# A change to a kernel

A Trainium2 kernel in raw Bass. Each change is traced through the code before it is run; then its result is given, and at the end why.

## The inputs

From the reference program:

~~~python
D_MODEL = 1024
BATCH = 1
SEQ = 1024
DEPTH = 1
DEC_BATCH = 1
DEC_SEQ = 512
PAST_LEN = 128
HEAD_DIM = 64
DIFF_HEADS = 4
DIFF_QK_DIM = HEAD_DIM
DIFF_V_DIM = 2 * HEAD_DIM
GQA_HEADS = 8
GQA_KV_HEADS = 2
GQA_GROUP = GQA_HEADS // GQA_KV_HEADS
DIFF_WIDTH = DIFF_HEADS * DIFF_V_DIM
GQA_WIDTH = GQA_HEADS * HEAD_DIM
MIX_WIDTH = DIFF_WIDTH + GQA_WIDTH
COL_SIZES = (DIFF_HEADS * 2 * DIFF_QK_DIM,
             DIFF_HEADS * 2 * DIFF_QK_DIM,
             DIFF_HEADS * DIFF_V_DIM,
             GQA_HEADS * HEAD_DIM,
             GQA_KV_HEADS * HEAD_DIM,
             GQA_KV_HEADS * HEAD_DIM)
IN_COLS = sum(COL_SIZES)
SPLITS = [int(v) for v in np.cumsum(COL_SIZES)[:-1]]
ROPE_THETA = 500000.0
PARTIAL_ROPE_DIM = HEAD_DIM // 4
AXIAL_THETA = 10000.0
GRID_W = 64
Q_BLOCK = 128
N_MEM = 256
XATTN_HEADS = 4
XATTN_HEAD_DIM = D_MODEL // XATTN_HEADS
D_FF = 2816
CONV_WIDTH = 3
EPS = 1e-6
kernel_name = "hybrid_diff_gqa2d_memxattn_convffn_encoder"
def setup_inputs(seed: int = 0) -> dict:
    key = jax.random.key(seed)
    ks = jax.random.split(key, 26)
    f32 = jnp.float32
    def nrm(k, shape, scale):
        return jax.random.normal(k, shape, f32) * scale
    def gain(k, shape):
        return 1.0 + 0.02 * jax.random.normal(k, shape, f32)
    L = DEPTH
    return {
        "x_prompt": nrm(ks[0], (BATCH, SEQ, D_MODEL), 1.0),
        "x_sample": nrm(ks[1], (DEC_BATCH, DEC_SEQ, D_MODEL), 1.0),
        "mem_prompt": nrm(ks[2], (BATCH, N_MEM, D_MODEL), 1.0),
        "mem_sample": nrm(ks[3], (DEC_BATCH, N_MEM, D_MODEL), 1.0),
        "norm_mix_g": gain(ks[4], (L, D_MODEL)),
        "w_in": nrm(ks[5], (L, D_MODEL, IN_COLS), D_MODEL ** -0.5),
        "lambda_q1": nrm(ks[6], (L, DIFF_QK_DIM), 0.1),
        "lambda_k1": nrm(ks[7], (L, DIFF_QK_DIM), 0.1),
        "lambda_q2": nrm(ks[8], (L, DIFF_QK_DIM), 0.1),
        "lambda_k2": nrm(ks[9], (L, DIFF_QK_DIM), 0.1),
        "diff_subln_g": gain(ks[10], (L, DIFF_V_DIM)),
        "gqa_q_norm_g": gain(ks[11], (L, HEAD_DIM)),
        "gqa_k_norm_g": gain(ks[12], (L, HEAD_DIM)),
        "w_out": nrm(ks[13], (L, MIX_WIDTH, D_MODEL), MIX_WIDTH ** -0.5),
        "norm_xattn_g": gain(ks[14], (L, D_MODEL)),
        "norm_mem_g": gain(ks[15], (L, D_MODEL)),
        "w_xq": nrm(ks[16], (L, D_MODEL, D_MODEL), D_MODEL ** -0.5),
        "w_xkv": nrm(ks[17], (L, D_MODEL, 2 * D_MODEL), D_MODEL ** -0.5),
        "w_xo": nrm(ks[18], (L, D_MODEL, D_MODEL), D_MODEL ** -0.5),
        "norm_ffn_g": gain(ks[19], (L, D_MODEL)),
        "w_up": nrm(ks[20], (L, D_MODEL, 2 * D_FF), D_MODEL ** -0.5),
        "conv_w": nrm(ks[21], (L, CONV_WIDTH, 2 * D_FF), 0.5),
        "conv_b": nrm(ks[22], (L, 2 * D_FF), 0.02),
        "w_down": nrm(ks[23], (L, D_FF, D_MODEL), D_FF ** -0.5),
        "final_norm_g": gain(ks[24], (D_MODEL,)),
    }
def setup_inputs(seed=0):
    import zlib
    import numpy as np
    out = dict(_drawn_inputs(seed))
    spreads = {}
    factors = {'norm_mix_g': 2.926,
     'lambda_q1': 3.896,
     'lambda_k2': 8.0,
     'diff_subln_g': 4.718,
     'gqa_q_norm_g': 8.0,
     'gqa_k_norm_g': 8.0,
     'norm_xattn_g': 8.0,
     'norm_mem_g': 8.0,
     'norm_ffn_g': 5.308,
     'conv_b': 4.883,
     'final_norm_g': 2.858}
    for name, (base, spread) in spreads.items():
        noise = np.random.default_rng([zlib.crc32(name.encode()), seed]).standard_normal(out[name].shape)
        drawn = base * np.exp(spread * noise) if base else spread * noise
        out[name] = __import__('jax').numpy.asarray(drawn.astype(out[name].dtype))
    for name, factor in factors.items():
        out[name] = (out[name] * factor).astype(out[name].dtype)
    return out
~~~

## The kernel

This version passes the check below. Parts that the changes do not touch are left out, as marked.

~~~python
import itertools
import math
from collections import deque, namedtuple
from contextlib import ExitStack
import numpy as np
import concourse.bass as bass
from concourse import mybir
F32 = mybir.dt.float32
F32R = mybir.dt.float32r
ALU = mybir.AluOpType
ACT = mybir.ActivationFunctionType
AX = mybir.AxisListType
P = 128
D = 1024
KT = D // P
# ... lines 16 to 19 left out
N_MEM = 256
MEM_TOK = 2 * N_MEM
MT = MEM_TOK // P
HD = 64
DIFF_HEADS = 4
GQA_HEADS = 8
GQA_GROUPS = 2
X_HEADS = 4
# ... lines 28 to 30 left out
BANK = 512
# ... lines 32 to 42 left out
def make_constants(nc, ctx, block):
    ident = ctx.enter_context(nc.sbuf_tensor("ident", [P, P], F32))
# ... lines 45 to 51 left out
        nc.gpsimd.affine_select(out=ident[:, :], in_=ident[:, :], compare_op=ALU.not_equal, fill=1.0,
                                base=0, pattern=[[-1, P]], channel_multiplier=1).then_inc(made, 1)
        pool.wait_ge(made, 3)
    return ident, half, made
UNITS = [("diff", n) for n in range(DIFF_HEADS)] + [("gqa", n) for n in range(GQA_GROUPS)]
NU = len(UNITS)
PT = SEQS[0] // P
HSLOTS, PSLOTS, COLS = 3, 6, 16
# ... lines 60 to 67 stand in the diff
    pairs, now, score, turn, tile = [], 140.0, 0, 0, 0
    bounds = []
    for u, (kind, _) in enumerate(UNITS):
        diff = kind == "diff"
        begin = now
        for seg, (t0, S) in enumerate(SEGS):
            for head in range(1 if diff else 4):
                for q in range(0, S // P, 2):
                    step = length[kind][seg] * (0.87 if u == NU - 1 else 1.0)
                    pairs.append(Pair(len(pairs), u, diff, seg, head, t0 + q * P, t0, S, S // (2 * P), score, turn, tile, now, step))
                    score += 4 if diff else 2
# ... lines 79 to 82 left out
    return pairs, bounds
HOP = {"PE": 0.4, "DVE": 0.08, "ACT": 0.08, "POOL": 0.1}
OVERLAP = {"PE": 0.0, "DVE": 0.08, "ACT": 0.1, "POOL": 0.03}
RING = {"turn": "lo", "qk_turn": "qk_lo", "sumsq": "sub_mean", "spread": "finish", "total": "mean"}
PATIENCE = {"PE": 0.03, "DVE": 0.23, "ACT": 0.36, "POOL": 0.23, "SP": 0.0}
SHIFT = {
    "dl": {"coef": -20.2, "combine": 6, "eps_r": 29.7, "exp": 3.9, "finish": 8.6, "hi": 7.7, "inverse": -50.1, "lo": 9, "max":
          19.8, "mix": 5.2, "out": 11.2, "score": 1.3, "spread": -12.7, "store": 5.4, "sub_mean": 2, "sub_rstd": 11, "sumsq":
          -72.3, "turn": -0.5},
    "ds": {"coef": -18.7, "combine": -16.4, "eps_r": -16.7, "exp": -3.3, "finish": -31.2, "hi": -6.7, "inverse": 43.7, "lo": 8.4,
          "max": -15.7, "mix": 5.1, "out": 7.2, "score": -5.6, "spread": -0.8, "store": 0.8, "sub_mean": 21.1, "sub_rstd": -38.7,
          "sumsq": -22.8, "turn": 1.8},
    "gl": {"exp": -5.7, "hi": -3.5, "inverse": -0.7, "lo": -21.9, "max": -3.2, "merge": -28.7, "mix": 1, "out": -2.2, "scale": 0.3,
          "score": -1.7, "store": 28.5, "turn": 0.4},
    "gs": {"exp": -4.8, "hi": -4, "inverse": -1.6, "lo": -1.4, "max": -4.5, "merge": -0.6, "mix": -36.7, "out": -2.9, "scale":
# ... lines 98 to 105 left out
    if kind in ("proj", "nat", "qk_turn", "qk_hi", "qk_lo", "v_split", "rope", "head_mean", "head_rstd", "head_norm", "turn_round", "rope_add"):
# ... lines 107 to 112 left out
        self.after = {}
    def put(self, engine, due, takes, kind, what, *after):
        rank = due + self.shift.get(stage_of(kind, what), {}).get(kind, 0.0) if self.shift else due
        self.steps[engine].setdefault(kind, []).append((due, rank, takes, what))
        self.after[kind, what] = (engine, [o for o in after if o])
# ... lines 118 to 169 left out
def plan(pairs, bounds):
    steps = Plan(RING, PATIENCE, OVERLAP, HOP, SHIFT)
    put = steps.put
# ... lines 173 to 178 left out
        h, part = i // 4, i % 4
# ... lines 180 to 218 left out
    for i in range(NU * NT):
# ... lines 220 to 228 left out
        for s in range(4):
            slices = [("w_split", (u, 2 * s)), ("w_split", (u, 2 * s + 1))] if t == 0 else []
            if s:
                bank = ("proj", (i, s - 1))
            elif 0 < i <= NT:
                bank = ("nat", (i - 2,)) if i >= 2 else ("mem_row_out", ())
            else:
                bank = ("nat", (i - 1,)) if i else None
# ... lines 237 to 240 left out
        done = begin + 3 * gap + 1.1
# ... lines 242 to 253 left out
        else:
            first = i == DIFF_HEADS * NT
# ... lines 256 to 281 left out
    for p in pairs:
# ... lines 283 to 286 left out
        tiles = p.unit * NT + (PT if long else NT) - 1
# ... lines 288 to 293 left out
                put("PE", b, by_seg(0.46, 0.23), "score", (p, n, qt, 0), ("qk_lo", (tiles,)), olds[0], *early)
# ... lines 295 to 302 left out
                    put("PE", b, by_seg(0.91, 0.46), "score", (p, n, qt, 0), slot, ("qk_lo", (tiles,)))
# ... lines 304 to 320 left out
        first = max(ready + 0.2, free)
        free = first + space * p.chunks + 1.05
        whole = ("combine", (p, p.score + 3)) if p.diff else ("scale", (p, p.score + 1))
        merged = None if prev is None else ("out", (prev,)) if prev.diff else ("merge", (prev,))
        for c in range(p.chunks):
            b = first + space * c
            older = (p, c - 2) if c >= 2 else (prev, prev.chunks + c - 2) if prev else None
            put("PE", b, 0.46, "turn", (p, c), whole, ("turn", (p, c - 1)) if c else None)
            put("ACT", b + 0.6, 0.6, "hi", (p, c), ("turn", (p, c)), ("mix", older) if older else None)
            put("DVE", b + 1.25, 0.69, "lo", (p, c), ("hi", (p, c)))
            put("PE", b + space + 0.05, 0.72 if p.diff else 0.5, "mix", (p, c), ("lo", (p, c)), ("mix", (p, c - 1)) if c else merged,
                ("v_split", (tiles,)), ("nat", (NT - 1,)) if p.no == 0 else None)
        b = first + space * (p.chunks + 1) + 0.3
        if p.diff:
            put("POOL", ready, 0.6, "eps_r", (p,), ("exp", (p, p.score + 2, 0)), ("sub_mean", (pairs[p.no - 2],)) if p.no >= 2 else None)
            put("ACT", b, 0.85, "out", (p,), ("mix", (p, p.chunks - 1)), ("spread", (prev,)) if prev else None)
            put("PE", b + 1.0, 0.3, "sumsq", (p,), ("out", (p,)))
            put("DVE", b + 1.6, 0.15, "sub_mean", (p,), ("sumsq", (p,)), ("eps_r", (p,)))
            put("POOL", b + 2.0, 1.4, "sub_rstd", (p,), ("sub_mean", (p,)))
            put("PE", b + 3.6, 0.5, "spread", (p,), ("sub_rstd", (p,)))
            put("DVE", b + 4.4, 0.45, "finish", (p,), ("spread", (p,)))
            put("SP", b + 5.0, 0.13, "store", (p,), ("finish", (p,)))
        else:
            put("ACT", b, 0.38, "out", (p,), ("mix", (p, p.chunks - 1)), merged)
# ... lines 345 to 347 left out
    before = [p for p in pairs if p.unit == NU - 2][-1]
    for k in range(KT):
        put("SP", begin + 2 + 3 * k, 0.5, "out_load", (k,), ("proj", (NU * NT - 1, 3)),
            ("mix", (before, before.chunks - 1)))
        for part in range(2):
            put("POOL", begin + 12 + 11 * k + 5 * part, 1.8, "out_split", (k, part), ("out_load", (k,)))
    whole = [p for p in pairs if p.unit == NU - 1 and p.seg == 0][-1]
    for t in range(EARLY):
# ... lines 356 to 361 stand in the diff
    order = plan(pairs, bounds)
    ring, entries = {}, []
    for _, kind, what in order["PE"]:
        if kind in RING:
            key = (kind, what[0] if kind in ("qk_turn", "total") else what[0].no, what[1] if kind == "turn" else 0)
            ring[key] = len(entries)
            entries.append((kind, what))
    diff_pairs = [p.no for p in pairs if p.diff]
    n_diff = len(diff_pairs)
    last_unit = [p for p in pairs if p.unit == NU - 1]
    with ExitStack() as ctx:
# ... lines 373 to 393 left out
        mixed, sq = sb("mixed", [P, 2, 2 * P]), sb("sq", [P, 2 * P])
# ... lines 395 to 421 left out
        ps_s = ctx.enter_context(nc.psum_tensor("t_scores", [P, 2, 1024], F32))
        ps_t = ctx.enter_context(nc.psum_tensor("t_turn", [P, 2, BANK], F32))
# ... lines 424 to 436 left out
        value_stored, key_stored = [sem(f"value_stored{s}") for s in range(2)], [sem(f"key_stored{s}") for s in range(2)]
# ... lines 438 to 443 left out
        pool_step, roped, v_split = sem("pool_step"), sem("roped"), sem("v_split")
        qk_turned, qkhi_done, qklo_done = sem("qk_turned"), sem("qkhi_done"), sem("qklo_done")
        score_done, max_done, exp_done = sem("score_done"), sem("max_done"), sem("exp_done")
        inv_done, coef_done, combined, scaled = sem("inv_done"), sem("coef_done"), sem("combined"), sem("scaled")
        turned, pthi_done, ptlo_done, mix_done = sem("turned"), sem("pthi_done"), sem("ptlo_done"), sem("mix_done")
        copied, sq_done, sumsq_done, sub_mean_done = sem("copied"), sem("sq_done"), sem("sumsq_done"), sem("sub_mean_done")
        eps_done, sub_rstd_done, sub_diag_done = sem("eps_done"), sem("sub_rstd_done"), sem("sub_diag_done")
        spread_done, finished, merged = sem("spread_done"), sem("finished"), sem("merged")
        mixed_stored = [sem(f"mixed_stored{s}") for s in range(2)]
        out_loaded, out_split, tile_hi, tile_split, tile_loaded = [sem(f"out_loaded{k}") for k in range(2)], sem("out_split"), sem("tile_hi"), sem("tile_split"), [sem(f"tile_loaded{t}") for t in range(EARLY)]
# ... lines 454 to 477 left out
        def _(sp):
            sp.dma_start(gain_cols[:, :, :], a["gain_cols"]).then_inc(gains_loaded, 16)
            for _, kind, what in order["SP"]:
# ... lines 481 to 489 left out
                elif kind == "value_store":
                    h, o = what
                    sp.wait_ge(value_out, 4 * h + o + 1)
                    sp.dma_start(value_scratch[o * P:(o + 1) * P, h * X_HD:(h + 1) * X_HD],
                                 value_res[:, o % 2, :]).then_inc(value_stored[o % 2], 16)
# ... lines 495 to 499 left out
                elif kind == "x_load":
                    t, = what
                    if t >= 2:
                        sp.wait_ge(x_split, t - 1)
                        sp.wait_ge(squared, MT + t - 1)
# ... lines 505 to 516 left out
                elif kind == "axial_load":
                    sp.wait_ge(roped, DIFF_HEADS * NT)
                    for e in range(2):
                        sp.wait_ge(key_stored[e], 16 * X_HEADS)
# ... lines 521 to 527 left out
                elif kind == "store":
                    p, = what
                    unit = UNITS[p.unit][1]
                    if p.diff:
                        sp.wait_ge(finished, p.no + 1)
                        sp.dma_start(mix_scratch[unit * P:(unit + 1) * P, p.row:p.row + 2 * P],
                                     mixed[:, p.no % 2, :]).then_inc(mixed_stored[p.no % 2], 16)
                    else:
                        sp.wait_ge(merged, p.no - n_diff + 1)
                        top = DIFF_HEADS * P + (unit * 4 + p.head) * HD
                        sp.dma_start(mix_scratch[top:top + HD, p.row:p.row + 2 * P],
                                     mixed[0:HD, p.no % 2, :]).then_inc(mixed_stored[p.no % 2], 16)
# ... lines 540 to 555 left out
        def _(pool):
            nc.gpsimd.memset(ones[:, :], 1.0).then_inc(consts_made, 1)
            steps = 0
            for _, kind, what in order["POOL"]:
# ... lines 560 to 597 left out
                elif kind == "v_split":
# ... lines 599 to 613 left out
                    lo = v_lo[:, u % 2, t, :] if diff else v_hi[:, u % 2, t, HD:P]
# ... lines 615 to 621 left out
                elif kind == "rope":
# ... lines 623 to 626 left out
                    if UNITS[u][0] == "diff":
# ... lines 628 to 637 left out
                        nc.gpsimd.tensor_tensor(x, rot_a[:, 0:4, 0:16], rot_b[:, 0:4, 0:16], ALU.add).then_inc(roped, 1)
# ... lines 639 to 658 left out
                elif kind == "rope_add":
# ... lines 660 to 664 left out
                    nc.gpsimd.tensor_tensor(both, *(r[:, 4:5, :].to_broadcast([P, 2, HD]) for r in (rot_a, rot_b)),
                                            ALU.add).then_inc(roped, 1)
# ... lines 667 to 671 left out
                elif kind == "eps_r":
# ... lines 673 to 676 left out
                    pool.wait_ge(exp_done, n + 3)
# ... lines 678 to 691 left out
        def _(pe):
# ... lines 693 to 698 left out
            for _, kind, what in order["PE"]:
                if kind == "kv":
# ... lines 701 to 707 left out
                    for kk in range(4):
# ... lines 709 to 711 left out
                        for o in range(MT if part < 2 else 2):
# ... lines 713 to 720 left out
                            for j, (l, r) in enumerate(trio):
                                ins = nc.tensor.matmul(out, l, r, start=(k == 0 and j == 0 and (part >= 2 or o % 2 == 0)),
                                                       stop=(k == KT - 1 and j == 2 and (part >= 2 or o % 2 == 1)))
                    ins.then_inc(kv_done, 1)
# ... lines 725 to 731 left out
                elif kind == "mem_row":
                    pe.wait_ge(diag_made, MT)
                    nc.tensor.matmul(ps_o[:, :], ones[:, :], mem_diag[:, :], start=True, stop=True).then_inc(row_spread, 1)
                elif kind == "proj":
# ... lines 736 to 748 left out
                    for k in (2 * s, 2 * s + 1):
# ... lines 750 to 752 left out
                        for j, (l, r) in enumerate(((hh, w_hi), (hh, w_lo), (hl, w_hi))):
                            ins = nc.tensor.matmul(proj_bank(i), l, r[:, k, :], start=(k == 0 and j == 0),
                                                   stop=(k == KT - 1 and j == 2))
                    ins.then_inc(proj_done, 1)
                elif kind == "qk_turn":
                    i, = what
                    pe.wait_ge(roped, i + 1)
# ... lines 760 to 765 left out
                    for v, part in enumerate(parts):
                        ins = nc.tensor.transpose(ps_t[:, slot, v * P:(v + 1) * P], part, ident[:, :])
                    ins.then_inc(qk_turned, 1)
                elif kind == "score":
# ... lines 770 to 772 left out
                    if n == 0 and m == 0:
                        pe.wait_ge(key_out, 2 * X_HEADS)
                        pe.wait_ge(value_out, MT * X_HEADS)
                    elif n:
                        pe.wait_ge(exp_done, n + m - 1)
# ... lines 778 to 780 left out
                    bank = lambda z, c: ps_s[:, z % 2, c * BANK:(c + 1) * BANK]
                    if p.diff:
                        for c, keys in chunks:
                            nc.tensor.matmul(bank(n + m, c), x[:, m, tile], x[:, 2 + m, keys], start=True, stop=False)
                        for c, keys in chunks if m else []:
                            for z in range(2):
                                rows = slice(z * HD, (z + 1) * HD)
                                ins = nc.tensor.matmul(bank(n + z, c), x[rows, z, tile], x[rows, 4, keys], start=False, stop=True)
                                if c == chunks[-1][0]:
                                    ins.then_inc(score_done, 1)
                    else:
                        for c, keys in chunks:
                            nc.tensor.matmul(bank(n, c), x[:, p.head, tile], x[:, 4, keys], start=True, stop=False)
                            ins = nc.tensor.matmul(bank(n, c), x[:, p.head, tile], x[:, 5, keys], start=False, stop=True)
                        ins.then_inc(score_done, 1)
                elif kind == "turn":
# ... lines 797 to 802 left out
                    for kk in range(2):
                        for qt in range(2):
                            n = p.score + (2 * qt if p.diff else qt)
                            keys = slice((2 * c + kk) * P, (2 * c + kk + 1) * P)
                            ins = nc.tensor.transpose(ps_t[:, slot, kk * 2 * P + qt * P:kk * 2 * P + (qt + 1) * P],
                                                      prob[:, n % PSLOTS, keys], ident[:, :])
                    ins.then_inc(turned, 1)
                elif kind == "mix":
# ... lines 811 to 813 left out
                    if c == 0:
                        pe.wait_ge(v_split, p.unit * NT + (PT if p.seg == 0 else NT))
                        if p.no > n_diff:
                            pe.wait_ge(merged, p.no - n_diff)
                        elif p.no:
                            pe.wait_ge(copied, p.no)
                        else:
                            pe.wait_ge(nat_filled, NT)
                    for kk in range(2):
                        vt = p.t0 // P + 2 * c + kk
                        vh, vl = v_hi[:, p.unit % 2, vt, :], v_lo[:, p.unit % 2, vt, :]
                        ph, pl = (x[:, n % 2, kk * 2 * P:(kk + 1) * 2 * P] for x in (pt_hi, pt_lo))
                        trio = [(vh, ph), (vh, pl)] + ([(vl, ph)] if p.diff else [])
                        for j, (l, r) in enumerate(trio):
# ... lines 828 to 833 stand in the diff
                    slot = ring_slot("sumsq", p.no)
                    for qt in range(2):
                        ins = nc.tensor.matmul(ps_t[:, slot, qt:qt + 1], sq[:, qt * P:(qt + 1) * P], ones[:, 0:1],
                                               start=True, stop=True)
                    ins.then_inc(sumsq_done, 1)
                elif kind == "spread":
                    p, = what
                    pe.wait_ge(sub_diag_done, 2 * p.no + 2)
# ... lines 842 to 844 left out
        def _(act):
            for _, kind, what in order["ACT"]:
# ... lines 847 to 856 left out
                elif kind == "square":
# ... lines 858 to 860 left out
                    if j < MT:
# ... lines 862 to 880 left out
                elif kind == "value_out":
# ... lines 882 to 886 left out
                    if v >= 2:
                        act.wait_ge(value_stored[v % 2], 16 * (v // 2))
                    nc.scalar.activation(value_res[:, v % 2, :], value_bank(o), ACT.Copy, scale=rstd[:, o:o + 1]).then_inc(value_out, 1)
                elif kind == "nat":
                    i, = what
                    act.wait_ge(proj_done, 4 * i + 4)
                    if i < NT:
                        act.wait_ge(rstd_done, MT + i + 1)
# ... lines 895 to 904 left out
                elif kind == "qk_hi":
# ... lines 906 to 909 left out
                    if UNITS[i // NT][0] == "diff":
                        for m in range(2):
# ... lines 912 to 914 left out
                            ins = nc.scalar.copy(x[other, 2 + m, tile], ps_t[rows, slot, P:2 * P])
                        ins.then_inc(qkhi_done, 1)
# ... lines 917 to 921 left out
                elif kind == "exp":
# ... lines 923 to 926 left out
                    nc.scalar.activation(prob[:, n % PSLOTS, 0:p.keys], ps_s[:, n % 2, 0:p.keys], ACT.Exp,
                                         bias=max_neg[:, n % COLS:n % COLS + 1],
                                         accum_out=row_sum[:, n % COLS:n % COLS + 1]).then_inc(exp_done, 1)
                elif kind == "hi":
                    p, c = what
                    n, slot = p.turn + c, ring["turn", p.no, c] % 2
                    act.wait_ge(turned, n + 1)
# ... lines 934 to 936 left out
                elif kind == "out":
                    p, = what
                    act.wait_ge(mix_done, p.turn + p.chunks)
                    if p.diff:
                        if p.no >= 2:
                            act.wait_ge(*stored_before(p))
                        nc.scalar.copy(mixed[:, p.no % 2, :], ps_o[:, 0:2 * P]).then_inc(copied, 1)
# ... lines 944 to 946 left out
                        nc.scalar.activation(sq[:, :], mixed[:, p.no % 2, :], ACT.Square).then_inc(sq_done, 1)
                    else:
                        if p.no > n_diff:
                            act.wait_ge(merged, p.no - n_diff)
# ... lines 951 to 953 left out
                elif kind == "mix_hi":
# ... lines 955 to 957 left out
                    nc.scalar.copy(h_hi[0][:, :, cols], h_raw[0][:, :, cols]).then_inc(tile_hi, 1)
# ... lines 959 to 971 left out
        def _(dve):
            steps = 0
            for _, kind, what in order["DVE"]:
# ... lines 975 to 1015 left out
                elif kind == "head_mean":
                    i, = what
                    dve.wait_ge(nat_filled, i + 1)
                    if i > DIFF_HEADS * NT:
                        dve.wait_ge(roped, i)
                    else:
                        dve.wait_ge(roped, DIFF_HEADS * NT)
# ... lines 1023 to 1038 left out
                elif kind == "qk_lo":
# ... lines 1040 to 1043 left out
                    if UNITS[i // NT][0] == "diff":
                        for m in range(2):
# ... lines 1046 to 1048 left out
                            ins = nc.vector.tensor_tensor(x[rows, 4, tile], ps_t[rows, slot, P:2 * P], f32(x[rows, 2 + m, tile]),
                                                          ALU.subtract)
                        ins.then_inc(qklo_done, 1)
# ... lines 1052 to 1063 left out
                elif kind == "inverse":
                    p, n = what
                    dve.wait_ge(exp_done, n + 1)
# ... lines 1067 to 1096 left out
                elif kind == "merge":
# ... lines 1098 to 1100 left out
                    nc.vector.tensor_tensor(mixed[0:HD, p.no % 2, :], ps_o[0:HD, 0:2 * P], sq[0:HD, :], ALU.add).then_inc(merged, 1)
                elif kind == "mix_lo":
# ... lines 1103 to 1105 left out
                    nc.vector.tensor_tensor(h_lo[0][:, :, cols], h_raw[0][:, :, cols], f32(h_hi[0][:, :, cols]),
                                            ALU.subtract).then_inc(tile_split, 1)
                if kind == "fold" and what[0] == MT + 2:
# ... lines 1109 to 1117 left out
                    nc.vector.tensor_scalar(head_gain[:, 0, :], head_gain[:, 0, :], QK_SCALE, None, ALU.mult).then_inc(lam_step, 1)
                elif kind == "fold" and what[0] == MT + 5:
                    dve.wait_ge(lam_exp, 1)
                    nc.vector.tensor_tensor(lam[:, 1:2], lam[:, 3:4], lam[:, 2:3], ALU.subtract).then_inc(lam_step, 1)
                    dve.wait_ge(lam_step, 5)
                    nc.vector.tensor_scalar(lam[:, 0:1], lam[:, 1:2], -LAMBDA_INIT, None, ALU.add).then_inc(lam_step, 1)
                    dve.wait_ge(lam_step, 6)
        n_pairs, n_scores = len(pairs), pairs[-1].score + 2
# ... lines 1126 to 1132 stand in the diff
TPC = BANK // P
EB = X_HD // P
XU = X_HEADS * CH
KB = 1024
FLOOR = 17056
H_AT = [64 * KB, 96 * KB, 128 * KB]
SAMPLE = range(SEQS[0] // P, NT)
XO_TILES = [0, 1, 2, 3, 8, 9, 10, 11, 4, 5, 6, 7]
LAST = FT - 1
# ... lines 1142 to 1147 left out
PRODUCT_BANK = {"w11": 2, "w12": 2, "s2": 3, "s3": 3, "s1": 0, "s4": 0, "w22": 1}
# ... lines 1149 to 1180 left out
def rest_plan():
    still = {e: 0.0 for e in ("PE", "DVE", "ACT", "POOL", "SP")}
    steps = Plan({}, still, still, {"PE": 0.4, "DVE": 0.1, "ACT": 0.1, "POOL": 0.12}, {})
    put = steps.put
# ... lines 1185 to 1191 left out
    for t in range(both):
# ... lines 1193 to 1210 left out
        for part in range(4):
# ... lines 1212 to 1223 left out
        done = b + 11.2
# ... lines 1225 to 1231 left out
        bank = ("h_hi" if raw(t - 2) else "h_lo", (t - 2,)) if t >= 2 else None
        if t == NT:
            bank = ("exp", (XU - 1, 1, 1))
        elif t == NT + 1:
            bank = ("pt_lo", (XU - 1,))
# ... lines 1237 to 1250 left out
        for part in range(4):
# ... lines 1252 to 1255 left out
        for part in range(2):
            put("POOL", b - (28 if h else 6) + 2 * part, 1.8, "k_split", (h, part), ("k_load", (h,)))
            put("POOL", b - (24 if h else 2) + 2 * part, 1.8, "v_split", (h, part), ("v_load", (h,)))
    for u in range(XU):
# ... lines 1260 to 1288 left out
        for e in range(EB):
            bank = ("o_out", (u - 1, e)) if u else ("y", (NT - 1,))
# ... lines 1291 to 1297 left out
        for part in range(2):
# ... lines 1299 to 1314 left out
def weight_slots(nc, tag, at, count, shape, step):
    hi = [nc.alloc_sbuf_tensor_at(f"{tag}_hi{k}", shape, F32R, offset=FLOOR + at + step * k) for k in range(count)]
    lo, raw = [[nc.alloc_sbuf_tensor_at(f"{tag}_{z}{k}", shape, d, offset=FLOOR + at + step * k + step // 2) for k in range(count)]
               for z, d in (("lo", F32R), ("raw", F32))]
    return hi, lo, raw
def rest_phase(nc, block, a, key_scratch, value_scratch, mix_scratch, o_scratch, x1, x2, sums, x_rows, y_rows, ident, half,
               wo_hi, wo_lo, h_hi, h_lo, h_raw, sems, done):
    order = rest_plan()
    both = 2 * NT
    with ExitStack() as ctx:
# ... lines 1325 to 1327 left out
        wxq_lo, wxq_raw = [[sb(f"wxq_{z}{s}", [P, KT, X_HD], at * KB, d) for s, at in enumerate((160, 8))] for z, d in (("lo", F32R), ("raw", F32))]
# ... lines 1329 to 1331 left out
        q_hi, q_lo = [[sb(f"q_{z}{s}", [P, EB, BANK], (48 + 8 * s + 4 * n) * KB, F32R) for s in range(2)] for n, z in enumerate(("hi", "lo"))]
        pt_hi, pt_lo = [[sb(f"pt_{z}{s}", [P, 2, BANK], (168 + 8 * s + 4 * n) * KB, F32R) for s in range(2)] for n, z in enumerate(("hi", "lo"))]
# ... lines 1334 to 1359 left out
        wop_lo, wop_raw = [{n: sb(f"{n}_{z}", [P, BANK], (at + 2) * KB, d) for n, at in W_OPERANDS.items()}
                           for z, d in (("lo", F32R), ("raw", F32))]
        wd_hi = [sb(f"wd_hi{c}", [P, BANK], at * KB, F32R) for c, at in enumerate(DOWN_SLOTS)]
        wd_lo, wd_raw = [[sb(f"wd_{z}{c}", [P, BANK], (at + 2) * KB, d) for c, at in enumerate(DOWN_SLOTS)] for z, d in (("lo", F32R), ("raw", F32))]
        we_hi = [sb(f"we_hi{c}", [P, BANK], at * KB, F32R) for c, at in enumerate((0, 4))]
        we_lo, we_raw = [[sb(f"we_{z}{c}", [P, BANK], (at + 2) * KB, d) for c, at in enumerate((0, 4))] for z, d in (("lo", F32R), ("raw", F32))]
# ... lines 1366 to 1368 left out
        g_raw = [sb(f"g_raw{c}", [P, 2 * BANK], at * KB) for c, at in enumerate((196, 200))]
# ... lines 1370 to 1378 left out
        x_p = sb("x_p", [P, PTILES, D], 32 * KB)
        gain_p, junk_p = sb("gain_p", [P, D], 96 * KB), sb("junk_p", [P, D], 100 * KB)
        small = 204 * KB
        def tiny(n, s):
            nonlocal small
            small += (4 * math.prod(s[1:]) + 31) // 32 * 32
            assert FLOOR + small <= 229376
            return sb(n, s, small - (4 * math.prod(s[1:]) + 31) // 32 * 32)
# ... lines 1387 to 1393 stand in the diff
        score_bank = lambda g: bank[:, (4 + g) * BANK:(5 + g) * BANK]
        p_bank = bank[:, 6 * BANK:8 * BANK].rearrange("p (m c) -> p m c", m=2)
        one_bank = lambda b: bank[:, b * BANK:(b + 1) * BANK]
        down_bank = lambda n: one_bank(4 + n % 4)
        tap_of = lambda j, s, i: taps[:, j, s, i:i + 1]
        gain_loaded, taps_loaded = sem("gain_loaded"), sem("taps_loaded")
        x_loaded_mo, x_loaded_xo = [sem(f"x_loaded_mo{s}") for s in range(4)], [sem(f"x_loaded_xo{s}") for s in range(3)]
        y_stored_mo, y_stored_xo = [sem(f"y_stored_mo{s}") for s in range(4)], [sem(f"y_stored_xo{s}") for s in range(3)]
        m_loaded = [sem(f"m_loaded{s}") for s in range(4)]
        m_hi_done, m_split, acc_done, y_done = sem("m_hi_done"), sem("m_split"), sem("acc_done"), sem("y_done")
# ... lines 1404 to 1409 left out
        score_done, max_done, exp_done, inv_done, prob_done = sem("score_done"), sem("max_done"), sem("exp_done"), sem("inv_done"), sem("prob_done")
# ... lines 1411 to 1415 left out
        def _(pool):
            pool.wait_ge(*done.mixed)
            pool.wait_ge(*done.merged)
            pool.wait_ge(done.tiles, EARLY)
            for stored in done.stored:
                pool.wait_ge(*stored)
            nc.clear_and_free_semaphores([z for z in sems if z not in done.kept])
# ... lines 1423 to 1476 left out
        def _(sp):
            sp.wait_ge(*done.roped)
            sp.dma_start(gain[:, :], a["norm_xattn_g"][0].partition_broadcast(P)).then_inc(gain_loaded, 16)
            sp.dma_start(taps[:, :, :, :], a["taps"]).then_inc(taps_loaded, 16)
            for _, kind, what in order["SP"]:
                if kind == "x_load":
                    t, = what
                    slot, loaded, stored, turn = x_slot(t)
                    if t < NT:
                        if t >= 4:
                            sp.wait_ge(stored, 16 * (turn - 1))
                            sp.wait_ge(normed_done, t - 3)
                        elif t == 0:
                            sp.wait_ge(*done.turned)
                        elif t == 2:
                            sp.wait_ge(*done.mixed)
                        src = x_rows(t)
                    else:
                        j, tile = t - NT, XO_TILES[t - NT]
                        sp.wait_ge(y_stored_mo[tile % 4], 16 * (tile // 4 + 1))
                        if j >= 3:
                            sp.wait_ge(stored, 16 * (turn - 1))
# ... lines 1499 to 1503 left out
                elif kind == "m_load":
                    t, = what
                    if t >= NT:
                        j = t - NT
                        for e in range(EB):
                            sp.wait_ge(o_stored[XO_TILES[j] // TPC][e], 16 * X_HEADS)
                        if j >= 2:
                            sp.wait_ge(acc_done, 4 * (t - 1))
# ... lines 1512 to 1514 left out
                    if t == TPC:
                        sp.wait_ge(*done.scored)
                    elif t == 2 * TPC:
                        sp.wait_ge(*done.mixed)
                        sp.wait_ge(*done.turned)
                        for stored in done.stored:
                            sp.wait_ge(*stored)
# ... lines 1522 to 1526 left out
                elif kind == "y_store":
                    t, = what
                    slot, loaded, stored, turn = x_slot(t)
                    sp.wait_ge(y_done, t + 1)
                    tile = t if t < NT else XO_TILES[t - NT]
                    sp.dma_start((x1 if t < NT else x2)[tile * P:(tile + 1) * P, :], slot[:, :]).then_inc(stored, 16)
                elif kind == "wxq_load":
# ... lines 1534 to 1536 left out
                    elif h == 1:
                        sp.wait_ge(acc_done, 4 * NT)
                    else:
                        sp.wait_ge(*done.turned)
                    sp.dma_start(wxq_raw[h % 2][:, :, :], a["w_xq_heads"][h]).then_inc(wxq_loaded[h % 2], 16)
                elif kind == "k_load":
# ... lines 1543 to 1545 left out
                    else:
                        sp.wait_ge(acc_done, 4 * NT)
                    sp.dma_start(k_raw[h % 2][:, :, :],
                                 key_scratch[h * X_HD:(h + 1) * X_HD, :].rearrange("(e p) m -> p e m", p=P)).then_inc(k_loaded[h % 2], 16)
                elif kind == "v_load":
# ... lines 1551 to 1553 left out
                    else:
                        sp.wait_ge(acc_done, 4 * NT)
                        for stored in done.values:
                            sp.wait_ge(*stored)
# ... lines 1558 to 1571 left out
                elif kind == "block_load":
# ... lines 1573 to 1575 left out
                    if z < 2:
                        sp.wait_ge(*done.turned)
# ... lines 1578 to 1732 left out
        def _(pool):
            steps = 0
            for _, kind, what in order["POOL"]:
# ... lines 1736 to 1741 left out
                elif kind == "wxq_split":
                    h, part = what
                    if h == 0 and part == 0:
                        pool.wait_ge(*done.merged)
                        for stored in done.stored:
                            pool.wait_ge(*stored)
# ... lines 1748 to 1754 left out
                elif kind in ("k_split", "v_split"):
                    h, part = what
                    if kind == "k_split":
                        pool.wait_ge(k_loaded[h % 2], 16 * (h // 2 + 1))
                        hi, lo, raw = (z[h % 2][:, part, :] for z in (k_hi, k_lo, k_raw))
                    else:
                        pool.wait_ge(v_loaded[h % 2], 16 * (h // 2 + 1))
                        hi, lo, raw = (z[h % 2][:, 2 * part:2 * part + 2, :] for z in (v_hi, v_lo, v_raw))
# ... lines 1763 to 1765 left out
                    nc.gpsimd.tensor_tensor(lo, raw, f32(hi), ALU.subtract).then_inc(k_split if kind == "k_split" else v_split, 1)
# ... lines 1767 to 1786 left out
            def split_down(i, c):
# ... lines 1788 to 1791 left out
                hi, lo, raw = (z[2][:, c * BANK:(c + 1) * BANK] for z in (w_hi, w_lo, stage))
# ... lines 1793 to 1795 left out
                nc.gpsimd.tensor_tensor(lo, raw, f32(hi), ALU.subtract).then_inc(w_split[2], 1)
# ... lines 1797 to 1896 left out
        def _(pe):
            def sample_up(i, s, k):
# ... lines 1899 to 1904 left out
                for j, (l, r) in enumerate(((wh, hh), (wh, hl), (wl, hh))):
                    ins = nc.tensor.matmul(one_bank(s), l, r, start=(k == 0 and j == 0), stop=(k == KT - 1 and j == 2))
                if k == KT - 1:
                    ins.then_inc(up_done, 1)
            for _, kind, what in order["PE"]:
                if kind == "acc":
                    t, part = what
                    if part == 0:
                        if t < EARLY:
                            pe.wait_ge(done.tiles, t + 1)
                        else:
                            pe.wait_ge(m_split, t - EARLY + 1)
                        if t == 0:
                            pe.wait_ge(*done.weights)
                            pe.wait_ge(*done.exped)
                        if t == NT:
                            pe.wait_ge(q_split, EB * XU)
                        elif t == NT + 1:
                            pe.wait_ge(o_out_done, EB * XU)
# ... lines 1924 to 1929 stand in the diff
                        wh, wl = (wo_hi[k], wo_lo[k]) if t < NT else (wxo_hi[k], wxo_lo[k])
                        for c in range(D // BANK):
# ... lines 1932 to 1939 stand in the diff
                    if t == NT:
                        pe.wait_ge(exp_done, TPC * XU)
                    elif t == NT + 1:
                        pe.wait_ge(pt_split, XU)
                    elif t >= 2:
                        pe.wait_ge(*turn_read(t - 2))
                    else:
                        pe.wait_ge(*(done.merged if t else done.split_p))
                    for k in range(KT):
                        ins = nc.tensor.transpose(turn_bank(t)[:, k * P:(k + 1) * P], normed(t)[:, k * P:(k + 1) * P], ident[:, :])
                    ins.then_inc(norm_turned, 1)
                elif kind == "q":
# ... lines 1952 to 1962 left out
                    for k in range(4 * part, 4 * part + 4):
                        wh, wl = (w[h % 2][:, k, e * P:(e + 1) * P] for w in (wxq_hi, wxq_lo))
                        hh, hl = (x_[c][:, k, :] for x_ in (h_hi, h_lo))
                        for j, (l, r) in enumerate(((wh, hh), (wh, hl), (wl, hh))):
                            ins = nc.tensor.matmul(q_bank(e), l, r, start=(k == 0 and j == 0), stop=(k == KT - 1 and j == 2))
                    if part == 1:
                        ins.then_inc(q_done, 1)
                elif kind == "score":
# ... lines 1971 to 1977 left out
                    if u:
                        pe.wait_ge(exp_done, TPC * (u - 1) + 2 * g + 2)
                    m0 = 0 if c * BANK < SEQS[0] else N_MEM
                    for j in (2 * g, 2 * g + 1):
                        for e in range(EB):
                            qh, ql = (q[u % 2][:, e, j * P:(j + 1) * P] for q in (q_hi, q_lo))
                            kh, kl = (k[h % 2][:, e, m0:m0 + N_MEM] for k in (k_hi, k_lo))
                            for n, (l, r) in enumerate(((qh, kh), (qh, kl), (ql, kh))):
                                ins = nc.tensor.matmul(score_bank(g)[:, j % 2 * N_MEM:(j % 2 + 1) * N_MEM], l, r,
                                                       start=(e == 0 and n == 0), stop=(e == EB - 1 and n == 2))
                    ins.then_inc(score_done, 1)
                elif kind == "p_turn":
# ... lines 1990 to 1996 left out
                    for j, m in itertools.product((2 * g, 2 * g + 1), range(2)):
                        ins = nc.tensor.transpose(p_bank[:, m, j * P:(j + 1) * P], prob[:, j, m * P:(m + 1) * P], ident[:, :])
                    ins.then_inc(p_turned, 1)
                elif kind == "pv":
# ... lines 2001 to 2010 left out
                    for m in range(2):
                        vh, vl = (v[h % 2][:, m0 + m, e * P:(e + 1) * P] for v in (v_hi, v_lo))
                        ph, pl = (p[u % 2][:, m, :] for p in (pt_hi, pt_lo))
                        for j, (l, r) in enumerate(((vh, ph), (vh, pl), (vl, ph))):
                            ins = nc.tensor.matmul(o_bank(e), l, r, start=(m == 0 and j == 0), stop=(m == 1 and j == 2))
                    ins.then_inc(pv_done, 1)
# ... lines 2017 to 2024 left out
            def three(out, l_hi, l_lo, r_hi, r_lo, first, last, onto=False):
                for j, (l, r) in enumerate(((l_hi, r_hi), (l_hi, r_lo), (l_lo, r_hi))):
                    ins = nc.tensor.matmul(out, l, r, start=(first and j == 0), stop=(last and j == 2), skip_group_check=onto)
# ... lines 2028 to 2046 left out
            def product(i, name, k):
# ... lines 2048 to 2068 left out
                ins = three(one_bank(PRODUCT_BANK[name]), wop_hi[slot][:, mine], wop_lo[slot][:, mine],
                            hop_hi[PARTNER[name]][:, cols], hop_lo[PARTNER[name]][:, cols], opens and k == 0, k == HK - 1, not opens)
                if k == HK - 1:
                    ins.then_inc(op_done, 1)
# ... lines 2073 to 2096 left out
            def end_half(n, closing):
# ... lines 2098 to 2100 left out
                hi, lo, wh, wl = (e_hi, e_lo, we_hi, we_lo) if closing else (f_hi, f_lo, wd_hi, wd_lo)
# ... lines 2102 to 2128 left out
        def _(act):
# ... lines 2130 to 2244 left out
            first, second, whole = slice(0, BANK), slice(BANK, 2 * BANK), slice(0, 2 * BANK)
# ... lines 2246 to 2370 left out
        def _(dve):
            for _, kind, what in order["DVE"]:
                if kind == "m_lo":
                    t, = what
                    dve.wait_ge(m_hi_done, t - EARLY + 1)
                    hi, lo, raw = m_tiles(t)
# ... lines 2377 to 2683 left out
        wo_hi, wo_lo, wo_raw = weight_slots(nc, "wo", 0, KT, [P, D], 8 * KB)
        h_hi, h_lo, h_raw = [[nc.alloc_sbuf_tensor_at(f"h_{z}{c}", [P, KT, BANK], d, offset=FLOOR + H_AT[c] + 16 * KB * n)
                              for c in range(CH)] for z, d, n in (("hi", F32R, 0), ("lo", F32R, 1), ("raw", F32, 1))]
        sems = []
        done = trunk_phase(nc, block, made, sems, a, key_scratch, value_scratch, split_x, mix_scratch, ident, half, wo_hi, wo_lo, wo_raw,
                           h_hi, h_lo, h_raw)
# ... lines 2690 to 2711 left out
    cols = [[(DQ0 + u * P, P), (DK0 + u * P, P), (DV0 + u * P, P)] for u in range(DIFF_HEADS)]
# ... lines 2713 to 2743 left out
~~~

## The check

Each version is built for the chip and then run in the instruction-level simulator with its race detector on. The run must end, and the outputs must be finite and agree with the reference within bounds. A version can fail by a data race, a semaphore race, a deadlock, NaN or inf, wrong values, a read of memory that it has not written, or a refusal by the build. The simulator fills memory that was never written with NaN and refuses most reads of bytes that still belong to an earlier tile. The race detector takes semaphore waits and drains, with what follows from them, as order. Queue order serves between TensorE's matmuls and transposes, except in the row-tile case below; on another engine it does not order a compute instruction's write after an earlier compute instruction's read, whatever the distance. It also counts as data races, when nothing orders them, two engines on one PSUM bank and 32-partition quadrant, reads included; two matmuls from different row tiles of one tiling mode into one bank and quadrant; and two Pool instructions in which different Q7 cores both read or both write the same 16 partitions, the cores being counted from each operand's start partition. A wait on an engine's compute instruction covers its earlier compute instructions. Most reads of SBUF or PSUM bytes last written under another tensor's name are refused, padding included.

## Change 1, to the kernel above

~~~diff
--- before.py
+++ after.py
@@ -60,8 +60,8 @@
 NAT = 5 * P
 FOLDS = 4
 PARTS = 4 * X_HEADS
-EARLY = 2
-Done = namedtuple("Done", "roped turned scored exped split_p mixed merged stored values weights tiles kept")
+EARLY, FIRST_ACC = 2, 6
+Done = namedtuple("Done", "roped turned scored exped split_p mixed merged stored values weights tiles first kept")
 Pair = namedtuple("Pair", "no unit diff seg head row t0 keys chunks score turn tile start length")
 def unit_pairs():
     length = {"diff": (17.0, 8.6), "gqa": (7.4, 4.3)}
@@ -356,6 +356,11 @@
         put("SP", whole.start + 14 + t, 0.5, "mix_load", (t,), ("store", (whole,)))
         put("ACT", pairs[-2].start + 4 * t, 1.06, "mix_hi", (t,), ("mix_load", (t,)))
         put("DVE", pairs[-2].start + 4 * t + 1.2, 1.23, "mix_lo", (t,), ("mix_hi", (t,)))
+    last = pairs[-1]
+    for k in range(FIRST_ACC):
+        for c in range(D // BANK):
+            put("PE", last.start + 100 + 2 * k + c, 0.66, "first_acc", (k, c), ("mix_lo", (0,)), ("exp", (last, last.score, 0)),
+                ("out_split", (KT - 1, 1)))
     return steps.placed()
 def trunk_phase(nc, block, made, sems, a, key_scratch, value_scratch, split_x, mix_scratch, ident, half, wo_hi, wo_lo, wo_raw, h_hi, h_lo, h_raw):
     pairs, bounds = unit_pairs()
@@ -828,6 +833,16 @@
                             ins = nc.tensor.matmul(ps_o[:, 0:2 * P], l, r, start=(c == 0 and kk == 0 and j == 0),
                                                    stop=(c == p.chunks - 1 and kk == 1 and j == len(trio) - 1))
                     ins.then_inc(mix_done, 1)
+                elif kind == "first_acc":
+                    k, c = what
+                    if k == 0 and c == 0:
+                        pe.wait_ge(tile_split, 1)
+                        pe.wait_ge(out_split, 2 * KT)
+                        pe.wait_ge(exp_done, pairs[-1].score + 1)
+                    cols = slice(c * BANK, (c + 1) * BANK)
+                    hi, lo = h_hi[0][:, k, 0:P], h_lo[0][:, k, 0:P]
+                    for j, (l, r) in enumerate(((hi, wo_hi[k]), (hi, wo_lo[k]), (lo, wo_hi[k]))):
+                        nc.tensor.matmul(ps_s[:, 0, cols], l, r[:, cols], start=(k == 0 and j == 0), stop=(k == FIRST_ACC - 1 and j == 2))
                 elif kind == "sumsq":
                     p, = what
                     pe.wait_ge(sq_done, p.no + 1)
@@ -1126,7 +1141,7 @@
         done = Done((roped, NU * NT), (turned, pairs[-1].turn + pairs[-1].chunks), (score_done, n_scores), (exp_done, n_scores),
                     (ptlo_done, pairs[-1].turn + pairs[-1].chunks), (mix_done, pairs[-1].turn + pairs[-1].chunks),
                     (merged, n_pairs - n_diff), [(m, 16 * (n_pairs // 2)) for m in mixed_stored],
-                    [(v, 16 * MT * X_HEADS // 2) for v in value_stored], (out_split, 2 * KT), tile_split, [])
+                    [(v, 16 * MT * X_HEADS // 2) for v in value_stored], (out_split, 2 * KT), tile_split, ps_s[:, 0, :], [])
         done.kept.extend([z[0] for z in (*done[:7], *done.stored, *done.values, done.weights)] + [tile_split])
         return done
 CH = TOK // BANK
@@ -1387,7 +1402,7 @@
         stat, max_neg, row_sum, inv = tiny("stat", [P, 2, 2]), tiny("max_neg", [P, 4]), tiny("row_sum", [P, 4]), tiny("inv", [P, 4])
         taps, last_stat = tiny("taps", [P, 4, 2, FT]), tiny("last_stat", [P, NT, 2])
         bank = ctx.enter_context(nc.psum_tensor("r_bank", [P, 8 * BANK], F32))
-        acc = lambda t: bank[:, t % 2 * D:(t % 2 + 1) * D]
+        acc = lambda t: bank[:, t % 2 * D:(t % 2 + 1) * D] if t else done.first
         turn_bank = lambda t: bank[:, (4 + t % 2 * 2) * BANK:(6 + t % 2 * 2) * BANK]
         q_bank = lambda e: bank[:, e * BANK:(e + 1) * BANK]
         o_bank = lambda e: bank[:, (2 + e) * BANK:(3 + e) * BANK]
@@ -1924,6 +1939,9 @@
                         elif t >= 2:
                             pe.wait_ge(y_done, t - 1)
                     hi, lo, _ = m_tiles(t)
+                    onto = t == 0
+                    if onto and 2 * part < FIRST_ACC:
+                        continue
                     for k in (2 * part, 2 * part + 1):
                         if t == NT:
                             pe.wait_ge(wxo_split, 2 * k + 2)
@@ -1932,8 +1950,8 @@
                             cols = slice(c * BANK, (c + 1) * BANK)
                             for j, (l, r) in enumerate(((hi, wh), (hi, wl), (lo, wh))):
                                 ins = nc.tensor.matmul(acc(t)[:, cols], l[:, k, :], r[:, cols], start=(k == 0 and j == 0),
-                                                       stop=(k == KT - 1 and j == 2))
-                    ins.then_inc(acc_done, 1)
+                                                       stop=(k == KT - 1 and j == 2), skip_group_check=onto)
+                    ins.then_inc(acc_done, 1 + FIRST_ACC // 2 if onto else 1)
                 elif kind == "norm_turn":
                     t, = what
                     pe.wait_ge(normed_done, t + 1)
~~~

### Trace

**Step 1. The hunks in order.**
- H1: adds `FIRST_ACC = 6` and a `first` field to `Done`, before `kept`.
- H2: plans 12 PE steps `first_acc (k, c)`, k 0..5 and c 0..1, after `mix_lo (0,)`, `exp (last, last.score, 0)` and `out_split (7, 1)`.
- H3: emits them: three waits at (0,0), then three matmuls per step into `ps_s[:, 0, cols]`, reading `h_hi[0]`, `h_lo[0]`, `wo_hi[k]` and `wo_lo[k]`.
- H4: puts `ps_s[:, 0, :]` in `Done`.
- H5: `acc(0)` becomes `done.first`.
- H6: the rest phase skips parts 0..2 of tile 0.
- H7: the remaining matmuls get `skip_group_check=onto`, and `acc_done` rises by 4 at once for tile 0.

**Step 2. The tuple.** `Done` is built by position: seven pairs (roped to merged), stored, values, `(out_split, 2 * KT)`, `tile_split`, `ps_s[:, 0, :]`, `[]`. The names run "... weights tiles first kept", thirteen against thirteen. `done[:7]` still ends at merged, so `kept` collects the same semaphores.

**Step 3. Plan and placement.** `what` is two ints, the same form as `("out_split", (k, part))`, which already goes through `put` and `stage_of`. `first_acc` is not in `RING`, so the `ps_t` slot numbering does not count it. The key `("exp", (last, last.score, 0))` has the form of the printed `("exp", (p, p.score + 2, 0))`. The body of `placed` is left out.

Can the new PE waits close a cycle? Each has a matching predecessor: `tile_split >= 1` with `mix_lo (0,)`, `out_split >= 16` with `out_split (7, 1)`, and `exp_done >= last.score + 1` with the exp. None of those producers needs a `first_acc` result; nothing in the trunk waits on one, as it increments nothing. The weights come through `out_load`, which hangs on `("proj", ...)` and the mix of the unit before; `mix_lo (0,)` hangs on the store of `whole`, the last long pair of the last unit. The due time is `last.start + 100`, late in the phase. No cycle is visible.

**Step 4. Is bank slot 0 free when the first matmul starts?** Scores go to `ps_s[:, n % 2, ...]`. `score` grows by 4 or 2 per pair, so `last.score` is even: it uses slot 0, and `last.score + 1` uses slot 1. Exp n raises `exp_done` to n+1, so `exp_done >= pairs[-1].score + 1` covers exp number `last.score`, the last reader of slot 0. The max of that score comes before its exp, since exp takes `bias=max_neg[...]`; the lines that wait for it are left out, but a later score relies on the same wait, `pe.wait_ge(exp_done, n + m - 1)`. Earlier long scores, which filled columns 512:1024 of the slot, have smaller n and are covered as well.

The last score, if still to come, writes slot 1, two other banks. ACT and DVE then read slot 1 while PE writes slot 0: different banks, so no PSUM collision.

**Step 5. Operands.** `h_hi[0][:, k, 0:P]` is [128, 128] F32R, `wo_hi[k][:, cols]` is [128, 512] F32R, and the output is 512 fp32, one bank. For c=0 the bank is columns 0:512, for c=1 columns 512:1024. `tile_split >= 1` is met by `mix_lo (0,)`, first of its kind in list order; the wait of that step on `tile_hi` is in left-out lines, yet it reads `f32(h_hi[0][:, :, cols])` and needs it. Tile 1 is loaded and split in columns 128:256, disjoint from 0:128 though `h_raw` and `h_lo` share bytes. `out_split >= 2 * KT` is the full count of 8 × 2 Pool splits. Every operand is written under the name that is read.

**Step 6. Accumulation by hand.** At k=0, c=0, j=0 `start=True` clears the written bits of bank 0 over all four quadrants; k=0, c=1 does so for bank 1. From k=0, j=1 to k=5, j=2 they add. Other PE work may fall between (transposes into `ps_t`, mix into `ps_o`, scores into slot 1), but in other banks; the PSUM page of the Trainium skill confines a clear to the bank holding the output.

`stop=True` at k=5, j=2 does not end the accumulation on the chip: the skill says `last_mm` has no observable effect. In the rest phase `2 * part < 6` skips parts 0, 1, 2; part 3 runs k = 6, 7, where `start` is false, so both add onto set bits. Each of k 0..7 is used once, with the same three products. `skip_group_check=onto` covers the reopened group, as `three(..., onto)` already does.

**Step 7. Two names for one piece of PSUM.** Does tile 0 mix `t_scores` and `r_bank`? The matmuls of part 3 go to `acc(t)`, which for t=0 is the `t_scores` view; consumers printed here use the same lambda, though the `y` lines are left out. Where does slot 0 lie against `r_bank`? `norm_turn` 0 uses banks 4 and 5 after `done.split_p`, the readers of `ps_t`; `norm_turn` 1 uses 6 and 7 after `done.merged`, the readers of `ps_o`; that fits `ps_s` on banks 0 to 3. Slot 0 is then the old place of `acc(0)`. `acc(1)` takes banks 2 and 3 after `done.exped`, a wait still emitted at t=0, part 0, because the `continue` stands after the waits. `acc(2)` overwrites banks 0 and 1 after `y_done >= 1`, and starts with `start=True` under `r_bank`, so later reads meet that name.

**Step 8. The counts.** `1 + FIRST_ACC // 2 if onto else 1` groups as (1+3) or 1. Tile 0 once gave four increments of 1, now one of 4, so `4 * NT` and `4 * (t - 1)` keep their meaning. The value 4 arrives at the last matmul of k=7, and PE finishes in order, so it covers the early reads of `h_hi[0]` and `wo`. The printed waits use multiples of 4; one for 1 to 3 would only be met later, and none is printed. Is 4 legal on a matmul? The skill's overview says compute semaphores step by 1; `then_inc` takes a count, and no refusal is printed. This stays a small doubt about the build.

**Step 9. Semaphore clearing.** The Pool block clears all of `sems` not in `kept`. The three semaphores that `first_acc` waits on, `tile_split`, `out_split` and `exp_done`, are all kept, through `[tile_split]`, `done.weights` and `done.exped`. A `first_acc` placed after the last mix therefore waits on nothing being cleared.

**Step 10. Names in Python.** `cols`, `hi` and `lo` become locals of the PE function and are set before use in the branch. `continue` in the rest loop skips only the matmuls and increment of that part; `ins` is set in part 3.

**Step 11. Weighing.** No certain fault was found. The riskiest new access is the `first_acc` write into score slot 0, closed by `pe.wait_ge(exp_done, pairs[-1].score + 1)` with an even `last.score`. Remaining doubts are the increment of 4 and the left-out readers of `acc(0)`. The forecast is that the version passes.

Verdict before the run: it passes the check (chance of passing: 82 in 100).

### Result

The version passed the check. It also gave the right result on a Trainium2 chip.

## Why change 1 passed

A near version read memory that it had not written, or went out of bounds:

~~~text
RuntimeError: Attempt to read data for psum tensor r_bank (id: 5) accessed memory that's potentially conflicting with
  - t_scores (line 427, 
~~~

From that version to this one:

~~~diff
--- before.py
+++ after.py
@@ -62,5 +62,5 @@
 PARTS = 4 * X_HEADS
 EARLY, FIRST_ACC = 2, 6
-Done = namedtuple("Done", "roped turned scored exped split_p mixed merged stored values weights tiles kept")
+Done = namedtuple("Done", "roped turned scored exped split_p mixed merged stored values weights tiles first kept")
 Pair = namedtuple("Pair", "no unit diff seg head row t0 keys chunks score turn tile start length")
 def unit_pairs():
@@ -1142,5 +1142,5 @@
                     (ptlo_done, pairs[-1].turn + pairs[-1].chunks), (mix_done, pairs[-1].turn + pairs[-1].chunks),
                     (merged, n_pairs - n_diff), [(m, 16 * (n_pairs // 2)) for m in mixed_stored],
-                    [(v, 16 * MT * X_HEADS // 2) for v in value_stored], (out_split, 2 * KT), tile_split, [])
+                    [(v, 16 * MT * X_HEADS // 2) for v in value_stored], (out_split, 2 * KT), tile_split, ps_s[:, 0, :], [])
         done.kept.extend([z[0] for z in (*done[:7], *done.stored, *done.values, done.weights)] + [tile_split])
         return done
@@ -1403,5 +1403,5 @@
         taps, last_stat = tiny("taps", [P, 4, 2, FT]), tiny("last_stat", [P, NT, 2])
         bank = ctx.enter_context(nc.psum_tensor("r_bank", [P, 8 * BANK], F32))
-        acc = lambda t: bank[:, t % 2 * D:(t % 2 + 1) * D]
+        acc = lambda t: bank[:, t % 2 * D:(t % 2 + 1) * D] if t else done.first
         turn_bank = lambda t: bank[:, (4 + t % 2 * 2) * BANK:(6 + t % 2 * 2) * BANK]
         q_bank = lambda e: bank[:, e * BANK:(e + 1) * BANK]
~~~

The place most likely to break was tile 0's sum, which is opened in the trunk and closed in the rest phase. `first_acc` writes k 0 to 5 into `ps_s[:, 0, cols]`, under the name `t_scores`. Part 3 then adds k 6 and 7 with `start` false, so these matmuls must read what is already there.

`acc = lambda t: ... if t else done.first` keeps both halves on the `t_scores` view. `ps_s[:, 0, :]` and the `first` field carry that view across.

The near version lacks those three lines, so its `acc(0)` is `bank[:, 0:D]` of `r_bank`. Its message names a read through `r_bank` of memory that conflicts with `t_scores`. The reader is likely part 3's accumulating matmul; the message names no instruction. The deciding rule is the check's: most reads of bytes last written under another tensor's name are refused. If the two views share an address, the chip would see no difference; that version is not run there.

Slot 0 is free in time because `last.score` is even and `pe.wait_ge(exp_done, pairs[-1].score + 1)` covers its last exp. The accumulation holds because, as the PSUM page says, a matmul with the flag off adds where the written bits are set, and `last_mm` changes nothing.

The trace in hindsight. The forecast was right. Step 7 decided it, with step 6 for the accumulation and step 4 for the free slot.

Step 7 has one false phrase: "consumers printed here use the same lambda". The only printed uses of `acc(t)` are the PE matmul writes; the lines that read the sum out are left out. Its placing of slot 0 on `r_bank` banks 0 and 1 was inferred from the waits, as not all the other allocations are printed; the near message, naming the two tensors as conflicting, supports an overlap.

Step 4 also rested on left-out max waits, and step 3 on the left-out body of `placed`. The pass and the chip run settle step 8's doubt about the increment of 4, and the readers of `acc(0)`, for this kernel.

To carry over. When an accumulation group is split across two phases that hold overlapping PSUM tensors, check that the later matmuls without `start`, and the readers of the sum, use the tensor name under which the group was opened.
